# Transformer layer with windowed attention, pooling branch, routed experts, layer norms

A Trainium2 kernel in Tile, and a series of changes to it. Each change is traced through the code, then its result is given.

The kernel computes local attention with sinks, a gated pooling branch, an output projection with layer norm, a routed expert layer and a final layer norm. Most fp32 matmul operands are split by `split` into a high part on `act` and a low remainder on `dve`, and `mm3` adds three matmuls in PSUM. Raw expert weights, their split pairs and other large tiles share tag "b" of pool `big`, which has `NBIG` = 20 slots. `SEQ` lists the expert chunks in order, with chunks 4 and 5 of a block after chunks 0 to 3 of the next, and `LOADS` lists each distinct weight chunk once. `load_to` issues weight loads on `sp`, `w_split` makes the pairs, `chunk` multiplies them on `pe`, and the body enters `tc.manual_schedule()`, so each engine takes its instructions in the order of the code.

## The inputs

The reference program's inputs, by name, type and shape:

~~~text
x: float32 [1, 1024, 1024]
w_in: float32 [1, 1024, 3328]
b_in: float32 [1, 3328]
w_pool_mix: float32 [1, 4, 128, 128]
b_pool_mix: float32 [1, 4, 128]
pool_scale: float32 [1, 512]
attn_sink: float32 [1, 8]
w_pool_br: float32 [1, 512, 1024]
w_attn_br: float32 [1, 512, 1024]
w_o: float32 [1, 1024, 1024]
ln1_g: float32 [1, 1024]
ln1_b: float32 [1, 1024]
w_router_group: float32 [1, 1024, 4]
b_router_group: float32 [1, 4]
w_router_expert: float32 [1, 1024, 32]
b_router_expert: float32 [1, 32]
w_gate: float32 [1, 32, 1024, 512]
w_up: float32 [1, 32, 1024, 512]
w_down: float32 [1, 32, 512, 1024]
ln2_g: float32 [1, 1024]
ln2_b: float32 [1, 1024]
~~~

## The kernel

This version passes the check below. Parts that the changes do not touch are left out, as marked.

~~~python
import math
from contextlib import ExitStack
import numpy as np
import concourse.bass as bass
import concourse.tile as tile
from concourse import mybir
from concourse.bass import ds
from concourse._compat import with_exitstack
F32 = mybir.dt.float32
F32R = mybir.dt.float32r
BF = mybir.dt.bfloat16
I32 = mybir.dt.int32
AF = mybir.ActivationFunctionType
ALU = mybir.AluOpType
AX = mybir.AxisListType
PSUM = bass.MemoryType.PSUM
DRAM = bass.MemoryType.DRAM
S = 1024
D = 1024
NT = S // 128
KT = D // 128
HD = 64
NH = 8
NKV = 2
NG = 4
EPG = 8
NE = 32
DE = 512
ALPHA = 2.0 ** 0.25
EPS = 1e-5
OVF_MAX = 32
FIXED = 4
NV = NE - FIXED
CAPS = [128] * 7 + [96] * 9 + [64] * 12
RANKS = S + 128
NBIG = 20
def f(ap):
    return ap.bitcast(F32)
# ... lines 39 to 45 left out
):
# ... lines 47 to 56 left out
    const = ctx.enter_context(tc.tile_pool(name="const", bufs=1))
    big = ctx.enter_context(tc.tile_pool(name="big", bufs=NBIG))
    dram = ctx.enter_context(tc.tile_pool(name="dram", bufs=1, space=DRAM))
    ctx.enter_context(tc.manual_schedule())
    def bigtile(shape, dt, name):
        return big.tile(shape, dt, name=name, tag="b")
    def bcast(ap, n, parts=128):
        return bass.AP(tensor=ap.tensor, offset=ap.offset, ap=[[0, parts], [1, n]])
    x1d = dram.tile([S + 128, D], F32, name="x1d")
    accd = dram.tile([S + 128, D], F32, name="accd")
    tabd = dram.tile([RANKS * NE, 2], I32, name="tabd")
    ident = const.tile([128, 128], F32, name="ident")
    identb = const.tile([128, 128], BF, name="identb")
    maskb = const.tile([128, 2, 128], BF, name="maskb")
    sinkb = const.tile([128, NH], F32, name="sinkb")
    nsinkb = const.tile([128, NH], F32, name="nsinkb")
    def split(hi, lo, src):
        act.activation(hi, src, AF.Copy)
        dve.tensor_sub(lo, src, f(hi))
    def split_new(name, raw):
        hi, lo = [bigtile(list(raw.shape), F32R, name + a) for a in "hl"]
        split(hi, lo, raw)
        return hi, lo
    def mm3(ps, lhs, rhs, first, last):
        (lh, ll), (rh, rl) = lhs, rhs
        pe.matmul(ps, lh, rh, start=first, stop=False)
        pe.matmul(ps, lh, rl, start=False, stop=False)
        pe.matmul(ps, ll, rh, start=False, stop=last)
    HALF = [slice(0, 512), slice(512, 1024)]
    xh = [bigtile([128, 2, S], F32R, f"xh{j}") for j in range(4)]
    xl = [bigtile([128, 2, S], F32R, f"xl{j}") for j in range(4)]
    def xpair(k, sl):
        return xh[k // 2][:, k % 2, sl], xl[k // 2][:, k % 2, sl]
    pa = ExitStack()
    attc = pa.enter_context(tc.tile_pool(name="attc", bufs=1, reuse_waits="tile"))
    attp = pa.enter_context(tc.tile_pool(name="attw", bufs=1, reuse_waits="tile"))
    pap = pa.enter_context(tc.tile_pool(name="pap", bufs=1, space=PSUM, reuse_waits="tile"))
    xs = [bigtile([128, 2, D], F32, f"x{j}") for j in range(4)]
    def load_x(i):
        sp.dma_start(xs[i // 2][:, i % 2, :], x[i * 128:(i + 1) * 128])
# ... lines 97 to 103 left out
    bq = attc.tile([128, 768], F32, name="bq")
    sp.dma_start(bq, bcast(b_in[512:1280], 768))
    rope = attc.tile([128, NT, 2, HD], F32, name="rope")
# ... lines 107 to 109 left out
    maskf = attp.tile([128, 2, 128], F32, name="maskf", tag="pl", bufs=3)
    sp.dma_start(maskf, c_mask)
    sp.dma_start(sinkb, bcast(attn_sink, NH))
    bch = const.tile([128, 20], F32, name="bch")
# ... lines 114 to 120 left out
    def transpose_x(i):
        for kk in range(2):
            tag, bufs = (("s", 2), (f"pT{i % 2}", 1))[kk]
            ps = pap.tile([128, 4, 128], F32, name="xT", tag=tag, bufs=bufs)
            for c in range(4):
                k = 4 * kk + c
                pe.transpose(ps[:, c, :], xs[i // 2][:, i % 2, k * 128:(k + 1) * 128], ident)
            for c in range(2):
                j = 2 * kk + c
                split(xh[j][:, :, i * 128:(i + 1) * 128], xl[j][:, :, i * 128:(i + 1) * 128],
                      ps[:, 2 * c:2 * c + 2, :])
    def rope_apply(t, i, n, tmp):
        tv = t.rearrange("p (h a d) -> p h a d", h=n, a=2)
        sv = tmp.rearrange("p (h a d) -> p h a d", h=n, a=2)
        th = t.rearrange("p (h d) -> p h d", h=n)
        for a in range(2):
            pool.tensor_mul(sv[:, :, a, :], tv[:, :, 1 - a, :],
                            rope[:, i, 1, a * 32:(a + 1) * 32][:, None, :].to_broadcast([128, n, 32]))
        pool.tensor_mul(th, th, rope[:, i, 0, :][:, None, :].to_broadcast([128, n, HD]))
        pool.tensor_add(t, t, tmp)
    KV, KD = {}, {}
    def kv_proj(i):
        ps = pap.tile([128, 256], F32, name="kvp", tag="mt"[i % 2])
        for k in range(KT):
            mm3(ps, xpair(k, slice(i * 128, (i + 1) * 128)), (wkvh[:, k, :], wkvl[:, k, :]),
                k == 0, k == KT - 1)
        kv = attp.tile([128, 256], F32, name="kv", bufs=2)
        dve.tensor_add(kv, ps, bq[:, 512:768])
        tmp = attp.tile([128, 128], F32, name="ktmp", tag="tmpa")
        rope_apply(kv[:, 0:128], i, NKV, tmp)
        KV[i] = kv
    def kv_split(i):
        kv = KV[i]
        for h in range(NKV):
            split(vS[0][:, i, h, h * 64:(h + 1) * 64], vS[1][:, i, h, h * 64:(h + 1) * 64],
                  kv[:, 128 + h * 64:128 + (h + 1) * 64])
        kd = attp.tile([128, 2, NKV, 2, HD], F32R, name="kd", tag="ph", bufs=3)
        krv = kv[:, 0:128].rearrange("p (h d) -> p h d", h=NKV)
        for r in range(2):
            act.activation(kd[:, 0, :, r, :], krv, AF.Copy)
        for r in range(2):
            dve.tensor_sub(kd[:, 1, :, r, :], krv, f(kd[:, 0, :, r, :]))
        KD[i] = kd
    def k_transpose(i):
        ps = pap.tile([128, 2, NKV, 128], F32, name="kTp", tag="o")
        for a in range(2):
            for h in range(NKV):
                pe.transpose(ps[:, a, h, :], f(KD[i][:, a, h].rearrange("p r d -> p (r d)")), ident)
        for a in range(2):
            act.activation(kT[a][:, :, i * 128:(i + 1) * 128], ps[:, a], AF.Copy)
# ... lines 171 to 179 left out
    QS, QH, QP = {}, {}, {}
    def q_proj(i, k):
        if k == 0:
            QP[i] = pap.tile([128, 512], F32, name="qp", tag="m")
        mm3(QP[i], xpair(k, slice(i * 128, (i + 1) * 128)),
            (wqh[k // 4][:, k % 4, :], wql[k // 4][:, k % 4, :]), k == 0, k == KT - 1)
        if k == KT - 1:
            q = attp.tile([128, 512], F32, name="q")
            dve.tensor_add(q, QP[i], bq[:, 0:512])
            tmp = attp.tile([128, 512], F32, name="qtmp", tag="tmpa")
            rope_apply(q, i, NH, tmp)
            QP[i] = q
    def q_split(i):
        qh = attp.tile([128, NH, 2, HD], F32R, name="qh")
        split(qh[:, :, 0, :], qh[:, :, 1, :], QP[i].rearrange("p (h d) -> p h d", h=NH))
        QH[i] = qh
    def q_transpose(i, hh):
        if hh == 0:
            QS[i] = attp.tile([128, NH, 128], F32R, name="qs", bufs=2)
        ps = pap.tile([128, 4, 128], F32, name="qTp", tag="t")
        for c in range(4):
            h = 4 * hh + c
            pe.transpose(ps[:, c, :], f(QH[i][:, h].rearrange("p r d -> p (r d)")), ident)
        act.activation(QS[i][:, 4 * hh:4 * hh + 4, :], ps, AF.Copy)
    SC, PR, ST, PT, OP, RS = {}, {}, {}, {}, {}, {}
    def krange(b):
        return max(b - 1, 0), min(b + 1, NT - 1)
    def score(n):
# ... lines 208 to 211 left out
        ps = pap.tile([128, 384], F32, name="sc", tag="s", bufs=2)
# ... lines 213 to 219 left out
        if h == 0:
            ST[b] = attp.tile([128, 4, NH], F32, name="st", bufs=3)
# ... lines 222 to 226 left out
    def exps(n):
        b, h = divmod(n, NH)
        k0, k1 = krange(b)
        nk = k1 - k0 + 1
        ps, st = SC[n], ST[b]
        p = attp.tile([128, 384], F32, name="p", bufs=2)
        act.activation(p[:, :nk * 128], ps[:, :nk * 128], AF.Exp, bias=st[:, 1, h:h + 1],
                       scale=HD ** -0.5, accum_out=st[:, 2, h:h + 1])
        PR[n] = p
    def p_transpose(n):
        b, h = divmod(n, NH)
        g = h % 4
        k0, k1 = krange(b)
        for kt in range(k1 - k0 + 1):
            if g == 0:
                PT[kt] = pap.tile([128, 4, 128], F32, name="pT", tag=f"pT{kt}")
            pe.transpose(PT[kt][:, g, :], PR[n][:, kt * 128:(kt + 1) * 128], ident)
    PS = {}
    def pv_evac(b, kv):
        k0, k1 = krange(b)
        for kt in range(k1 - k0 + 1):
            ph = attp.tile([128, 4, 128], F32R, name="ph", bufs=3)
            pl = attp.tile([128, 4, 128], F32R, name="pl", bufs=3)
            split(ph, pl, PT[kt])
            PS[b, kv, kt] = ph, pl
    def pv(b, kv, kt):
        k0, k1 = krange(b)
        if kt > k1 - k0:
            return
        if kv == 0 and kt == 0:
            OP[b] = pap.tile([128, 512], F32, name="op", tag="o")
        ph, pl = PS[b, kv, kt]
        mm3(OP[b], (vS[0][:, k0 + kt, kv, :], vS[1][:, k0 + kt, kv, :]),
            (ph.rearrange("p g q -> p (g q)"), pl.rearrange("p g q -> p (g q)")),
            kv == 0 and kt == 0, kv == 1 and kt == k1 - k0)
    def norm_a(b):
        st = ST[b]
        dve.tensor_add(st[:, 3, :], sinkb, st[:, 1, :])
        act.activation(st[:, 3, :], st[:, 3, :], AF.Exp)
    def norm_b(b):
        st = ST[b]
        dve.tensor_add(st[:, 3, :], st[:, 3, :], st[:, 2, :])
        dve.reciprocal(st[:, 3, :], st[:, 3, :])
        rx = attp.tile([128, 4, 2, HD], F32, name="rx", tag="kv", bufs=2)
        act.activation(rx, st[:, 3, :].rearrange("p (k g) -> p g k", k=2)[:, :, :, None].to_broadcast(
            [128, 4, 2, HD]), AF.Copy)
        RS[b] = rx
    def r_transpose(b):
        rp = pap.tile([128, 4, 128], F32, name="rp", tag="t")
        for g in range(4):
            pe.transpose(rp[:, g, :], RS[b][:, g].rearrange("p k d -> p (k d)"), ident)
        rs = attp.tile([128, 512], F32, name="rs", tag="kv", bufs=2)
        act.activation(rs, rp.rearrange("p g q -> p (g q)"), AF.Copy)
        RS[b] = rs
    def o_evac(b):
        o = attp.tile([128, 4, 128], F32, name="o", tag="tmpa")
        dve.tensor_mul(o.rearrange("p g q -> p (g q)"), OP[b], RS[b])
        for j in range(2):
            split(oh[j][:, :, b * 128:(b + 1) * 128], ol[j][:, :, b * 128:(b + 1) * 128],
                  o[:, 2 * j:2 * j + 2, :])
    wqh, wql = [None, None], [None, None]
    def wq_split(h, part):
        if part == 0:
            wqh[h], wql[h] = [bigtile([128, 4, 512], F32R, f"wq{a}{h}") for a in "hl"]
        sl = slice(2 * part, 2 * part + 2)
        split(wqh[h][:, sl], wql[h][:, sl], wq[h][:, sl])
# ... lines 293 to 317 left out
    LA = 2
# ... lines 319 to 322 left out
    WH = {}
    def w_prefetch(key, c0, pool_):
        raw = pool_.tile([128, KT, 128], F32, name="wraw", tag="b" if pool_ is big else "wraw")
        sp.dma_start(raw, w_in[:, c0:c0 + 128].rearrange("(k p) c -> p k c", p=128))
        WH[key] = raw
    def hl_split(key, hl=None):
        if hl is None:
            hl = bigtile([128, 2, KT, 128], F32R, "ghl")
        split(hl[:, 0], hl[:, 1], WH[key])
        WH[key] = hl
    graw, GF = [None], [None]
    def gate_fill(half, k):
        if k == 0:
            GF[0] = pap.tile([128, 512], F32, name="gf", tag="m")
        hl = WH["g", 0]
        mm3(GF[0], (hl[:, 0, k, :], hl[:, 1, k, :]), xpair(k, HALF[half]), k == 0, k == KT - 1)
        if k == KT - 1:
            act.activation(graw[0][:, half, :], GF[0], AF.Identity, bias=bch[:, 12:13])
    N = NT * NH
# ... lines 342 to 384 left out
    gp = pb.enter_context(tc.tile_pool(name="gp", bufs=1, reuse_waits="tile"))
    gpp = pb.enter_context(tc.tile_pool(name="gpp", bufs=2, space=PSUM, reuse_waits="tile"))
    pmb = gp.tile([128, 2, 4], F32, name="pmb")
    sp.dma_start(pmb[:, 0], b_pool_mix.rearrange("g p -> p g"))
    sp.dma_start(pmb[:, 1], pool_scale.rearrange("(g p) -> p g", p=128))
    cnt = gp.tile([128, 4, 16], F32, name="cnt")
    sp.dma_start(cnt, bass.AP(tensor=c_cnt.tensor, offset=c_cnt.offset, ap=[[0, 128], [1, 64]]))
    mg = {}
    def br_prefetch(s):
# ... lines 394 to 396 left out
        raw = gp.tile([128, 4, 128], F32, name="braw")
# ... lines 398 to 405 left out
    def br_split(s):
        hl_split(("b", s), gp.tile([128, 2, 4, 128], F32R, name="bhl", bufs=2))
    def channels(key, half):
        ps = gpp.tile([128, 512], F32, name="gps", bufs=3)
        hl = WH[key]
        for k in range(KT):
            mm3(ps, (hl[:, 0, k, :], hl[:, 1, k, :]), xpair(k, HALF[half]), k == 0, k == KT - 1)
        return ps
    def branch(key, act_hi, act_lo, half):
        ps = gpp.tile([128, 512], F32, name="yps", bufs=3)
        hl = WH[key]
        for g in range(4):
            mm3(ps, (hl[:, 0, g, :], hl[:, 1, g, :]),
                (act_hi[g // 2][:, g % 2, HALF[half]], act_lo[g // 2][:, g % 2, HALF[half]]),
                g == 0, g == 3)
        return ps
    UORD = (3, 2, 1, 0)
    steps = [("a", j) for j in range(8)] + [("u", j) for j in UORD] + [("p", j) for j in range(8)]
    def prefetch(s):
        kind, j = steps[s]
        w_prefetch(("g", s), {"a": 1280 + 1024, "p": 1280, "u": 0}[kind] + j * 128, gp)
    P = {}
    def pool_setup():
        raw = gp.tile([128, 4, 128], F32, name="mraw", tag="braw")
        sp.dma_start(raw, w_pool_mix.rearrange("g c d -> c g d"))
        WH["mix"] = raw
        hl_split("mix", gp.tile([128, 2, 4, 128], F32R, name="mhl"))
        P["h"] = [bigtile([128, 2, S], F32R, f"ph{j}") for j in range(2)]
        P["l"] = [bigtile([128, 2, S], F32R, f"pl{j}") for j in range(2)]
    W2 = S + 16
    def pool_window(j):
# ... lines 437 to 440 left out
        for s in range(j + 1):
            dst = gp.tile([128, W2], F32, name="wsum", bufs=2)
# ... lines 443 to 447 left out
        pooled = gp.tile([128, S], F32, name="pooled")
        dve.scalar_tensor_tensor(pooled, src[:, 8:8 + S], 1.0 / w, u[:, 8:8 + S],
                                 op0=ALU.mult, op1=ALU.subtract)
        e = gp.tile([128, 16], F32, name="edge")
# ... lines 452 to 459 left out
    def pool_mix(j):
        hl, mix = P["pooled", j], WH["mix"]
        m = gp.tile([128, S], F32, name="pooled")
        for half in range(2):
            ps = gpp.tile([128, 512], F32, name="yps", bufs=3)
            mm3(ps, (mix[:, 0, j, :], mix[:, 1, j, :]), (hl[:, 0, HALF[half]], hl[:, 1, HALF[half]]),
                True, True)
            dve.tensor_scalar(m[:, HALF[half]], ps, pmb[:, 0, j:j + 1], pmb[:, 1, j:j + 1],
                              op0=ALU.add, op1=ALU.mult)
        split(P["h"][j // 2][:, j % 2], P["l"][j // 2][:, j % 2], m)
    SG = {}
    def project(s):
        kind, j = steps[s]
        last = s + 1 == len(steps)
        if kind == "u":
            dst = gp.tile([128, W2], F32, name="u")
# ... lines 476 to 479 left out
        else:
            dst = gp.tile([128, S], F32, name="sig", bufs=2)
# ... lines 482 to 494 left out
    def combine(s):
# ... lines 496 to 503 left out
        for half in range(2):
            yps = branch(("b", s), oh if kind == "a" else P["h"], ol if kind == "a" else P["l"], half)
            if kind == "p":
                dve.tensor_mul(sig[:, HALF[half]], yps, sig[:, HALF[half]])
            for q in range(2):
                m = mg[2 * half + q][:, j, :]
                sq = sig[:, half * 512 + q * 256:half * 512 + (q + 1) * 256]
                if kind == "a":
                    dve.tensor_mul(m, yps[:, q * 256:(q + 1) * 256], sq)
                else:
                    dve.tensor_add(m, m, sq)
    wo, woh, wol = [], [], []
    def load_wo(j):
        wo.append(bigtile([128, 2, D], F32, f"wo{j}"))
        sp.dma_start(wo[j], w_o[j * 256:(j + 1) * 256].rearrange("(k p) c -> p k c", p=128))
    tri = const.tile([128, 2, 128], BF, name="tri")
    pay = const.tile([128, NT, 2, 2], I32, name="pay")
    ovc = const.tile([128, 8, NE], F32, name="ovc")
    ordc = const.tile([128, 3 * NV], F32, name="ordc")
    crow = const.tile([128, 1], F32, name="crow")
    ahot = const.tile([128, NT, NE], BF, name="ahot")
    def routing_setup():
        trif = bigtile([128, 2, 128], F32, "trif")
        sp.dma_start(trif, c_tri)
        pool.tensor_copy(tri, trif)
        sp.dma_start(pay, c_pay)
        sp.dma_start(ovc.rearrange("p j e -> p (j e)"), bcast(c_ovf, 8 * NE))
# ... lines 531 to 535 left out
        zt = bigtile([128, D], F32, "zt")
        pool.memset(zt, 0.0)
        sp.dma_start(x1d[S:S + 128], zt)
        sp.dma_start(accd[S:S + 128], zt)
    br_prefetch(0)
    br_split(0)
    for s in range(len(steps)):
        if 0 < s < len(steps) - 1:
            prefetch(s + 1)
        if s:
# ... lines 546 to 548 left out
        if s == 8:
            pool_setup()
        if s == len(steps) - 2:
            load_wo(0)
            load_wo(1)
# ... lines 554 to 560 left out
    def split_wo(j):
        hi, lo = split_new(f"wo{j}", wo[j])
        woh.append(hi)
        wol.append(lo)
    split_wo(0)
    split_wo(1)
    MS = {}
    def m_split(i, k0=0, k1=KT):
        if i not in MS:
            MS[i] = bigtile([128, 2, KT, 128], F32R, "mhl")
        hl = MS[i]
        src = mg[i // 2][:, k0:k1, (i % 2) * 128:(i % 2) * 128 + 128]
        act.activation(hl[:, 0, k0:k1], src, AF.Copy)
        (dve if i == 0 else pool).tensor_sub(hl[:, 1, k0:k1], src, f(hl[:, 0, k0:k1]))
    m_split(0, 0, 7)
    combine(len(steps) - 1)
    m_split(0, 7, 8)
    split_wo(2)
# ... lines 579 to 581 left out
    rp_ = pc.enter_context(tc.tile_pool(name="rp", bufs=1, reuse_waits="tile"))
    rpp = pc.enter_context(tc.tile_pool(name="rpp", bufs=2, space=PSUM, reuse_waits="tile"))
    ln_gb = rp_.tile([128, 2, D], F32, name="ln_gb")
    ln_g, ln_b = ln_gb[:, 0], ln_gb[:, 1]
    wr = rp_.tile([128, KT, 36], F32, name="wr")
    sp.dma_start(wr[:, :, 0:4], w_rg.rearrange("(k p) c -> p k c", p=128))
    sp.dma_start(wr[:, :, 4:36], w_re.rearrange("(k p) c -> p k c", p=128))
    br = rp_.tile([128, 36], F32, name="br")
    sp.dma_start(br[:, 0:4], bcast(b_rg, 4))
    sp.dma_start(br[:, 4:36], bcast(b_re, 32))
    rc = rp_.tile([128, 48], F32, name="rc")
# ... lines 593 to 596 left out
    def rstd_of(r, v, t):
        ti = t.bitcast(I32)
        dve.tensor_scalar(ti, v.bitcast(I32), 1, None, op0=ALU.logical_shift_right)
        dve.tensor_scalar(r.bitcast(I32), ti, -1.0, float(0x5F3759DF), op0=ALU.mult, op1=ALU.add)
        for _ in range(3):
            dve.scalar_tensor_tensor(t, r, v, r, op0=ALU.mult, op1=ALU.mult)
            dve.tensor_scalar(t, t, -0.5, 1.5, op0=ALU.mult, op1=ALU.add)
            dve.tensor_mul(r, r, t)
    XR, Z, X1 = {}, {}, {}
    def load_xr(i):
        XR[i] = rp_.tile([128, D], F32, name="xr", bufs=2)
        sp.dma_start(XR[i], x[i * 128:(i + 1) * 128])
    def out_proj(i, k0, k1):
        hl = MS[i]
        if k0 == 0:
            Z[i] = [rpp.tile([128, 512], F32, name="z", bufs=4) for _ in range(2)]
        for k in range(k0, k1):
            for half in range(2):
                mm3(Z[i][half], (hl[:, 0, k, :], hl[:, 1, k, :]),
                    (woh[k // 2][:, k % 2, HALF[half]], wol[k // 2][:, k % 2, HALF[half]]),
                    k == 0, k == KT - 1)
    def norm1(i):
        xr = XR[i]
        r = rp_.tile([128, D], F32, name="r")
        st = rp_.tile([128, 2, 6], F32, name="bnst", bufs=2)
        for half in range(2):
            dve.scalar_tensor_tensor(r[:, HALF[half]], xr[:, HALF[half]], ALPHA, Z[i][half],
                                     op0=ALU.mult, op1=ALU.add)
            dve.bn_stats(st[:, half, :], r[:, HALF[half]])
        mv = rp_.tile([128, 8], F32, name="mv", bufs=2)
        dve.bn_aggr(mv[:, 0:2], st)
        dve.tensor_scalar(mv[:, 1:2], mv[:, 1:2], EPS, None, op0=ALU.add)
        rstd_of(mv[:, 2:3], mv[:, 1:2], mv[:, 3:4])
        x1 = rp_.tile([128, D], F32, name="x1", bufs=2)
        if i == NT - 1:
            for half in range(2):
                sl = HALF[half]
                dve.tensor_scalar(x1[:, sl], r[:, sl], mv[:, 0:1], mv[:, 2:3], op0=ALU.subtract,
                                  op1=ALU.mult)
                dve.tensor_mul(x1[:, sl], x1[:, sl], ln_g[:, sl])
                dve.tensor_add(x1[:, sl], x1[:, sl], ln_b[:, sl])
        else:
            dve.scalar_tensor_tensor(mv[:, 4:5], mv[:, 0:1], -1.0, mv[:, 2:3], op0=ALU.mult, op1=ALU.mult)
            act.activation(x1, r, AF.Identity, scale=mv[:, 2:3], bias=mv[:, 4:5])
            dve.tensor_mul(x1, x1, ln_g)
            dve.tensor_add(x1, x1, ln_b)
        X1[i] = x1
    def store1(i):
        x1 = X1[i]
        sp.dma_start(x1d[i * 128:(i + 1) * 128], x1)
        acc = rp_.tile([128, D], F32, name="acc", bufs=1)
        act.activation(acc, x1, AF.Copy, scale=ALPHA)
        sp.dma_start(accd[i * 128:(i + 1) * 128], acc)
    lg = rp_.tile([128, NT, 36], F32, name="lg")
    XT1, LP = {}, {}
    def x1_transpose(i):
        XT1[i] = rp_.tile([128, KT, 128], F32, name="x1T")
        for kk in range(2):
            ps = rpp.tile([128, 4, 128], F32, name="x1Tp", bufs=2)
            for c in range(4):
                k = 4 * kk + c
                pe.transpose(ps[:, c, :], X1[i][:, k * 128:(k + 1) * 128], ident)
            act.activation(XT1[i][:, 4 * kk:4 * kk + 4, :], ps, AF.Copy)
    def logits(i):
        LP[i] = rpp.tile([128, 36], F32, name="lp", bufs=1)
        for k in range(KT):
            pe.matmul(LP[i], XT1[i][:, k, :], wr[:, k, :], start=(k == 0), stop=(k == KT - 1))
    def logits_add(i):
        dve.tensor_add(lg[:, i, :], LP[i], br)
    RT = {}
    def bc(ap, shape):
        return ap.to_broadcast(shape)
    def route_a(t0, n):
        G = lg[:, t0:t0 + n, 0:4]
        E = lg[:, t0:t0 + n, 4:36].rearrange("p t (g e) -> p t g e", g=NG)
        w = rp_.tile([128, 12, 2], F32, name="rw", bufs=1)
        o = rp_.tile([128, 8, 2, 8], F32, name="ro", bufs=1)
# ... lines 674 to 677 left out
        def col(t, s):
            return t[:, :, None].to_broadcast(s)
        def row(t, s):
            return t[:, None, :].to_broadcast(s)
        def first(d, rev, scr, m, hot, s):
            dve.scalar_tensor_tensor(scr, d, 0.0, row(rev, s), op0=ALU.is_ge, op1=ALU.mult)
            dve.tensor_reduce(m, scr, axis=AX.X, op=ALU.max)
            dve.tensor_tensor(hot, scr, col(m, s), op=ALU.is_equal)
        d4, c4, hg = o4
        d8, c8, sel, h1, h2 = o8
        dve.tensor_reduce(v[0], G, axis=AX.X, op=ALU.max)
        dve.tensor_sub(d4, G, col(v[0], s4))
        first(d4, rev4, c4, v[1], hg, s4)
        act.activation(d4, d4, AF.Exp)
        em = rp_.tile([128, 2, NG, EPG], F32, name="em", tag="em1")[:, 0:n]
        dve.tensor_mul(em, E, hg[:, :, :, None].to_broadcast([128, n, NG, EPG]))
        dve.tensor_reduce(sel, em.rearrange("p t g e -> p t e g"), axis=AX.X, op=ALU.add)
        dve.tensor_reduce(v[2], d4, axis=AX.X, op=ALU.add)
        dve.tensor_reduce(v[3], sel, axis=AX.X, op=ALU.max)
        dve.tensor_sub(d8, sel, col(v[3], s8))
        first(d8, rev8, c8, v[4], h1, s8)
        dve.scalar_tensor_tensor(sel, h1, -3.0e38, sel, op0=ALU.mult, op1=ALU.add)
        dve.tensor_reduce(v[5], sel, axis=AX.X, op=ALU.max)
        dve.tensor_sub(d8, sel, col(v[5], s8))
        dve.tensor_sub(v[6], v[5], v[3])
        act.activation(v[7], v[6], AF.Exp)
        first(d8, rev8, c8, v[8], h2, s8)
        a = rp_.tile([128, 2, 2, NG, EPG], F32, name="ah", bufs=1)[:, :, 0:n]
        for c, h in ((0, h1), (1, h2)):
# ... lines 707 to 709 left out
        dve.tensor_add(ahot[:, t0:t0 + n, :], av[:, 0], av[:, 1])
        dve.scalar_tensor_tensor(v[9], v[7], 1.0, v[2], op0=ALU.add, op1=ALU.mult)
        dve.reciprocal(v[9], v[9])
        dve.tensor_copy(pay[:, t0:t0 + n, 0, 1].bitcast(F32), v[9])
        dve.tensor_mul(pay[:, t0:t0 + n, 1, 1].bitcast(F32), v[7], v[9])
        RT[t0] = av
    def rank(t0, n):
        rk = rpp.tile([128, 2, NE], F32, name="rk", bufs=1)
        for q in range(n):
            i = t0 + q
            for t in range(i):
                pe.matmul(rk[:, q, :], tri[:, 1, :], ahot[:, t, :], start=(t == 0), stop=False)
            pe.matmul(rk[:, q, :], tri[:, 0, :], ahot[:, i, :], start=(i == 0), stop=True)
        RT[t0] = rk, RT[t0]
    def route_b(t0, n):
        rk, av = RT[t0]
        m = rp_.tile([128, 2, NE], F32, name="rm", tag="em1")[:, 0:n]
        dve.tensor_add(m, rk, eio[:, None, :].to_broadcast([128, n, NE]))
        idf = rp_.tile([128, 2, 2], F32, name="idf")
        for c in range(2):
            dve.tensor_mul(av[:, c], av[:, c], m)
            dve.tensor_reduce(idf[:, c, 0:n], av[:, c], axis=AX.X, op=ALU.add)
        idx = rp_.tile([128, 2, 2], I32, name="idx", bufs=2)
        dve.tensor_copy(idx[:, :, 0:n], idf[:, :, 0:n])
        for q in range(n):
            for c in range(2):
                pool.memset(spacer, 0.0)
                st = pool.indirect_dma_start(
                    out=tabd, out_offset=bass.IndirectOffsetOnAxis(ap=idx[:, c, q:q + 1], axis=0),
                    in_=pay[:, t0 + q, c, :], in_offset=None)
                for prev in SCAT:
                    tc.declare_no_dep(st.ins, prev.ins, reason="each row has one writer")
                SCAT.append(st)
    SCAT = []
    spacer = rp_.tile([1, 1], F32, name="spacer")
    RANK = {FIXED + q: r for q, r in enumerate(list(range(1, 7)) + [0] + list(range(7, NV)))}
    TWICE = next(p for p in RANK if RANK[p] == 0)
    ROWS = {p: CAPS[RANK[p]] if p in RANK else 128 for p in range(NE)}
    ROWS["v"] = ROWS["o"] = 128
    EXP = {p: p for p in range(FIXED)}
    BLOCKS = []
    for p in range(NE):
        BLOCKS.append((p, p))
        if p == TWICE:
            BLOCKS.append(("v", p))
    SEQ, prev = [], None
    for b, p in BLOCKS:
        SEQ += [(b, p, c) for c in range(4)] + ([prev + (4,), prev + (5,)] if prev else [])
        prev = b, p
    SEQ += [prev + (4,), prev + (5,)]
    LOADS = []
    for b, p, c in SEQ:
        if (p, c) not in LOADS:
            LOADS.append((p, c))
    W = {}
    def load_chunk(key, e):
        b, c = key
        t = bigtile([128, 2, D] if c > 3 else [128, 4, DE], F32, "we")
        if c < 4:
            src = (w_gate, w_up)[c // 2][e].rearrange("(k p) c -> p k c", p=128)[:, 4 * (c % 2):4 * (c % 2) + 4, :]
        else:
            src = w_down[e].rearrange("(k p) c -> p k c", p=128)[:, 2 * (c - 4):2 * (c - 4) + 2, :]
        sp.dma_start(t, src)
        W[key] = t
    loaded = [0]
    def load_to(n):
        while loaded[0] < min(n, len(LOADS)):
            key = LOADS[loaded[0]]
            expert(key[0])
            load_chunk(key, EXP[key[0]])
            loaded[0] += 1
    def expert(p):
        if p not in EXP:
            EXP[p] = nc.values_load(perm[0:1, RANK[p]:RANK[p] + 1], engines=[mybir.EngineType.SP], min_val=FIXED,
                                    max_val=NE - 1)
    load_xr(0)
    for i in range(NT):
        if i + 1 < NT:
            load_xr(i + 1)
            m_split(i + 1)
        load_to({0: 6, 2: 7, 4: 8, 6: 9}.get(i, 0))
        if i in (4, 6):
            route_a(i - 4, 2)
# ... lines 793 to 802 left out
        norm1(i)
        if i in (4, 6):
            route_b(i - 4, 2)
    load_to(16)
    logits(NT - 2)
    logits_add(NT - 2)
    x1_transpose(NT - 1)
# ... lines 810 to 817 left out
    slots = const.tile([128, FIXED, 2], I32, name="slots")
    sp.dma_start(slots, tabv[0:128, 0:FIXED, :])
    cn = rpp.tile([128, NE], F32, name="cn", tag="lp", bufs=1)
    for t in range(NT):
        pe.matmul(cn, tri[:, 1, :], ahot[:, t, :], start=(t == 0), stop=(t == NT - 1))
    cnf = const.tile([128, NE], F32, name="cnf")
# ... lines 824 to 826 left out
    mp = pd.enter_context(tc.tile_pool(name="mp", bufs=2, reuse_waits="tile"))
    mpp = pd.enter_context(tc.tile_pool(name="mpp", bufs=1, space=PSUM, reuse_waits="tile"))
    perm = const.tile([128, NV], I32, name="perm")
    novi = const.tile([128, 1], I32, name="novi")
    def order():
        sq = [128, NV, NV]
        key = mp.tile([128, NV], F32, name="key", bufs=1)
        dve.tensor_add(key, cnf[:, FIXED:], ordc[:, 0:NV])
        m = mp.tile(sq, F32, name="osq", tag="y")
        dve.tensor_tensor(m, key[:, None, :].to_broadcast(sq), key[:, :, None].to_broadcast(sq), op=ALU.is_gt)
        rk = mp.tile([128, NV], F32, name="rk", bufs=1)
        dve.tensor_reduce(rk, m, axis=AX.X, op=ALU.add)
        dve.tensor_tensor(m, rk[:, None, :].to_broadcast(sq), ordc[:, 2 * NV:, None].to_broadcast(sq),
                          op=ALU.is_equal)
        dve.tensor_mul(m, m, ordc[:, None, NV:2 * NV].to_broadcast(sq))
        dve.tensor_reduce(key, m, axis=AX.X, op=ALU.add)
        dve.tensor_copy(perm, key)
        OV["rk"] = rk
    OV = {}
    def overflow_setup():
        rk = OV["rk"]
        cap = mp.tile([128, NE], F32, name="cap", bufs=1)
        t = mp.tile([128, NV], F32, name="capt", bufs=1)
        pool.memset(cap[:, :FIXED], float(NE * ROWS[0]))
        pool.memset(cap[:, FIXED:], float(NE * CAPS[-1]))
        steps_ = [(q, CAPS[q - 1] - CAPS[q]) for q in range(1, NV) if CAPS[q - 1] != CAPS[q]] + [(1, ROWS["v"])]
        for q, d in steps_:
            dve.tensor_scalar(t, rk, float(q), float(NE * d), op0=ALU.is_lt, op1=ALU.mult)
            dve.tensor_add(cap[:, FIXED:], cap[:, FIXED:], t)
        ct = mp.tile([128, NE], F32, name="ct", bufs=1)
        dve.tensor_add(ct, cnf, ovc[:, 0, :])
        sh = [128, 8, NE]
        dve.tensor_add(ovc, ovc, cap[:, None, :].to_broadcast(sh))
        val = mp.tile(sh, F32, name="val", bufs=1)
        dve.tensor_tensor(val, ovc, ct[:, None, :].to_broadcast(sh), op=ALU.is_lt)
        pos = mp.tile([128, 8 * NE], F32, name="pos", bufs=1)
        vflat = val.rearrange("p j e -> p (j e)")
        dve.tensor_tensor_scan(pos, vflat, vflat, 0.0, op0=ALU.add, op1=ALU.bypass)
        dve.tensor_copy(novi, pos[:, 8 * NE - 1:])
        dve.tensor_mul(pos, pos, vflat)
        ctr = mp.tile([128, 1], F32, name="ctr", bufs=1)
        pool.memset(ctr, 1.0)
        OV.update(pos=pos, val=vflat, ctr=ctr)
    def overflow_next():
        v = mp.tile([128, 1], F32, name="ov", bufs=1)
        e = mp.tile([128, 1], I32, name="oe", bufs=1)
        ix = mp.tile([128, 1], I32, name="oix", bufs=1)
        dve.scalar_tensor_tensor(OV["val"], OV["pos"], OV["ctr"], ovc.rearrange("p j e -> p (j e)"),
                                 op0=ALU.is_equal, op1=ALU.mult, accum_out=v)
        dve.tensor_scalar(OV["ctr"], OV["ctr"], 1.0, None, op0=ALU.add)
        dve.tensor_copy(e, v)
        dve.tensor_scalar(e, e, NE - 1, None, op0=ALU.bitwise_and)
        dve.tensor_scalar(v, v, crow, None, op0=ALU.add)
        dve.tensor_copy(ix, v)
        return e, ix
    GA = 3
    XIN, XT, H, HT, IDX, WS = {}, {}, {}, {}, {}, {}
    def place(b, p):
        if p < FIXED:
            IDX[b] = slots[:, p, :]
            return
        expert(p)
        r0, n = (128 if b == "v" else 0), ROWS[b]
        IDX[b] = mp.tile([128, 2], I32, name="psl", bufs=8)
        sp.dma_start(IDX[b][:n], tabv[r0:r0 + n, ds(EXP[p], 1), :].rearrange("r o c -> r (o c)"))
    def gather(b):
        n = ROWS[b]
        XIN[b] = mp.tile([128, D], F32, name="xin", bufs=GA)
        pool.indirect_dma_start(out=XIN[b][:n], out_offset=None, in_=x1d,
                                in_offset=bass.IndirectOffsetOnAxis(ap=IDX[b][:n, 0:1], axis=0))
    def x_transpose(b):
        n = ROWS[b]
        XT[b] = mp.tile([128, 2, KT, 128], F32R, name="xinT", bufs=1)
        for kk in range(2):
            ps = mpp.tile([128, 4, 128], F32, name="xtp", bufs=2)
            for c in range(4):
                k = 4 * kk + c
                pe.transpose(ps[:, c, :n], XIN[b][:n, k * 128:(k + 1) * 128], ident[:n, :n])
            split(XT[b][:, 0, 4 * kk:4 * kk + 4, :n], XT[b][:, 1, 4 * kk:4 * kk + 4, :n], ps[:, :, :n])
    def w_split(key):
        WS[key] = split_new("we", W[key])
    GU, YP, YS = {}, {}, {}
    def chunk(b, p, c):
        wh, wl = WS[p, c]
        n = ROWS[b]
        if c < 4:
            t = c // 2
            if c % 2 == 0:
                GU[b, t] = mpp.tile([128, DE], F32, name=("gate", "up")[t])
            for k in range(4):
                kk = 4 * (c % 2) + k
                mm3(GU[b, t][:n], (XT[b][:, 0, kk, :n], XT[b][:, 1, kk, :n]), (wh[:, k, :], wl[:, k, :]),
                    kk == 0, kk == KT - 1)
        else:
            if c == 4:
                YP[b] = [mpp.tile([128, 512], F32, name="yp", bufs=2) for _ in range(2)]
            for k in range(2):
                kk = 2 * (c - 4) + k
                for half in range(2):
                    mm3(YP[b][half][:n], (HT[b][:, 0, kk, :n], HT[b][:, 1, kk, :n]),
                        (wh[:, k, HALF[half]], wl[:, k, HALF[half]]), kk == 0, kk == 3)
    def hidden(b):
        n = ROWS[b]
        sg = mp.tile([128, DE], F32, name="sg", bufs=1)
        act.activation(sg[:n], GU[b, 0][:n], AF.Silu)
        H[b] = mp.tile([128, DE], F32, name="h", bufs=1)
        dve.tensor_mul(H[b][:n], GU[b, 1][:n], sg[:n])
    def h_transpose(b):
        n = ROWS[b]
        ps = mpp.tile([128, 4, 128], F32, name="htp")
        for c in range(4):
            pe.transpose(ps[:, c, :n], H[b][:n, c * 128:(c + 1) * 128], ident[:n, :n])
        HT[b] = mp.tile([128, 2, 4, 128], F32R, name="hT")
        split(HT[b][:, 0, :, :n], HT[b][:, 1, :, :n], ps[:, :, :n])
    def finish(b):
        n = ROWS[b]
        y = mp.tile([128, D], F32, name="y")
        for half in range(2):
            act.activation(y[:n, HALF[half]], YP[b][half][:n], AF.Copy, scale=IDX[b][:n, 1:2].bitcast(F32))
        pool.indirect_dma_start(out=accd, out_offset=bass.IndirectOffsetOnAxis(ap=IDX[b][:n, 0:1], axis=0),
                                in_=y[:n], in_offset=None, compute_op=ALU.add)
    AHEAD, PLACE = 3, 6
    for q in range(2):
        place(*BLOCKS[q])
        gather(BLOCKS[q][0])
    for q in range(AHEAD):
        w_split(LOADS[q])
    x_transpose(0)
    order()
    NB = len(BLOCKS)
    ORD = {b: q for q, (b, p) in enumerate(BLOCKS)}
    for q in range(2, PLACE):
        place(*BLOCKS[q])
    for q in range(2, GA):
        gather(BLOCKS[q][0])
    first = {}
    last = {}
    for t, (b, p, c) in enumerate(SEQ):
        first.setdefault(LOADS.index((p, c)), t)
        last[LOADS.index((p, c))] = t
    SPLIT, room, q = [], [], 0
    for t, (b, p, c) in enumerate(SEQ):
        q = max(q, LOADS.index((p, c)))
        SPLIT.append(min(q + AHEAD + 1, len(LOADS)))
        room.append(NBIG - 2 * sum(last[k] >= t for k in range(SPLIT[t])) + (SPLIT[t - 1] if t else AHEAD))
    split_ = AHEAD
    for t, (b, p, c) in enumerate(SEQ):
        while split_ < SPLIT[t]:
            w_split(LOADS[split_])
            split_ += 1
        load_to(min([room[t] + SPLIT[t] - (SPLIT[t - 1] if t else AHEAD)] + room[t + 1:]))
        chunk(b, p, c)
        o = ORD[b]
        nxt = [t[0] for t in BLOCKS[o + 1:o + 1 + GA]] + [None] * GA
        if c == 3:
            hidden(b)
            if nxt[0] is not None:
                x_transpose(nxt[0])
            if o == 0:
                h_transpose(b)
            if o + PLACE < NB:
                place(*BLOCKS[o + PLACE])
            if nxt[GA - 1] is not None:
                gather(nxt[GA - 1])
            if o == 1:
                overflow_setup()
        if c == 5:
            finish(b)
            if nxt[0] is not None:
                h_transpose(nxt[0])
    ln_gb2 = bigtile([128, 2, D], F32, "ln_gb2")
    ln_g2, ln_b2 = ln_gb2[:, 0], ln_gb2[:, 1]
    sp.dma_start(ln_g2, bcast(ln2_g, D))
    sp.dma_start(ln_b2, bcast(ln2_b, D))
    epst = const.tile([128, 1], F32, name="epst")
    pool.memset(epst, EPS)
    nov = nc.values_load(novi[0:1, 0:1], min_val=0, max_val=OVF_MAX)
    with tc.For_i(0, nov, 1):
# ... lines 1005 to 1008 left out
        IDX["o"] = mp.tile([128, 2], I32, name="psl", bufs=8)
        pool.indirect_dma_start(out=IDX["o"], out_offset=None, in_=tabd,
                                in_offset=bass.IndirectOffsetOnAxis(ap=ix, axis=0))
        gather("o")
        x_transpose("o")
        for c in range(4):
            w_split(("o", c))
            chunk("o", "o", c)
        hidden("o")
        h_transpose("o")
        for c in (4, 5):
            w_split(("o", c))
            chunk("o", "o", c)
        finish("o")
    pd.close()
    lp2 = ctx.enter_context(tc.tile_pool(name="lp2", bufs=2, reuse_waits="tile"))
    R = {}
    for i in range(0, NT, 2):
        t = bigtile([128, 2, D], F32, "r2")
        for q in range(2):
            R[i + q] = t[:, q]
            sp.dma_start(R[i + q], accd[(i + q) * 128:(i + q + 1) * 128])
    def stats(i0):
        mv = lp2.tile([128, 2, 8], F32, name="mv2")
        st = lp2.tile([128, 2, 2, 6], F32, name="bnst2")
        for q in range(2):
            for c in range(2):
                dve.bn_stats(st[:, q, c, :], R[i0 + q][:, HALF[c]])
            dve.bn_aggr(mv[:, q, 0:2], st[:, q])
        v, r, t, u = mv[:, :, 1], mv[:, :, 2], mv[:, :, 3], mv[:, :, 4]
        act.activation(t, v, AF.Sqrt, bias=epst)
        dve.tensor_scalar(v, v, EPS, None, op0=ALU.add)
        dve.reciprocal(r, t)
        dve.tensor_mul(t, r, r)
        dve.tensor_mul(t, t, v)
        dve.tensor_scalar(t, t, -0.5, 1.5, op0=ALU.mult, op1=ALU.add)
        dve.tensor_mul(r, r, t)
        dve.scalar_tensor_tensor(u, mv[:, :, 0], -1.0, r, op0=ALU.mult, op1=ALU.mult)
        for q in range(2):
            act.activation(R[i0 + q], R[i0 + q], AF.Identity, scale=mv[:, q, 2:3], bias=mv[:, q, 4:5])
    def scale(i0):
        for q in range(2):
            i = i0 + q
            dve.tensor_mul(R[i], R[i], ln_g2)
            (dve if i == NT - 1 else pool).tensor_add(R[i], R[i], ln_b2)
            sp.dma_start(out[i * 128:(i + 1) * 128], R[i])
    for i0 in range(0, NT, 2):
        stats(i0)
        if i0:
            scale(i0 - 2)
    scale(NT - 2)
_INS = ['x', 'w_in', 'b_in', 'w_pool_mix', 'b_pool_mix', 'pool_scale', 'attn_sink', 'w_pool_br',
        'w_attn_br', 'w_o', 'ln1_g', 'ln1_b', 'w_router_group', 'b_router_group', 'w_router_expert',
        'b_router_expert', 'w_gate', 'w_up', 'w_down', 'ln2_g', 'ln2_b']
_OUTS = [((1, 1024, 1024), 'float32')]
def _constants():
# ... lines 1065 to 1102 left out
    r = np.arange(NV)
    c["c_ord"] = np.concatenate([NV - 1 - r, FIXED + r, r]).astype(f32)
    c["c_row"] = (S * NE + NE * p.astype(f32))[:, None].copy()
    return c
def kernel(**inputs):
# ... lines 1108 to 1115 left out
    for name, a in given.items():
        arrays[f"in_{name}_dram"] = a
        args.append(nc.dram_tensor(f"in_{name}_dram", a.shape, _mybir.dt.from_np(a.dtype), kind="ExternalInput").ap())
    for i, (shape, dtype) in enumerate(_OUTS):
        dt = _mybir.dt.from_np(np.dtype(dtype))
        args.append(nc.dram_tensor(f"out_{i}_dram", shape, dt, kind="ExternalOutput").ap())
    with _tile.TileContext(nc) as tc:
        kernel_body(tc, *args)
    r = _run(nc, [arrays], core_ids=[0])
    got = tuple(r.results[0][f"out_{i}_dram"] for i in range(len(_OUTS)))
    return got[0]
~~~

## The check

Each version is built for the chip and then run in the instruction-level simulator with its race detector on. The run must end, and the outputs must be finite and agree with the reference within bounds. A version can fail by a data race (a PSUM bank conflict among them), a semaphore race, a deadlock, NaN or inf, wrong values, a read of memory that it has not written, or a refusal by the build. The simulator fills memory that was never written with NaN and refuses most reads of bytes that still belong to an earlier tile. Tile gives a tile its slot at its first write; tiles of one tag take their slots in the order in which the code first writes them, while other ready work may be reordered; a deadlock over slots is found when the kernel is built.

## Change 1, to the kernel above

~~~diff
--- before.py
+++ after.py
@@ -803,7 +803,7 @@
         norm1(i)
         if i in (4, 6):
             route_b(i - 4, 2)
-    load_to(16)
+    load_to(15+1)
     logits(NT - 2)
     logits_add(NT - 2)
     x1_transpose(NT - 1)
@@ -945,7 +945,7 @@
             act.activation(y[:n, HALF[half]], YP[b][half][:n], AF.Copy, scale=IDX[b][:n, 1:2].bitcast(F32))
         pool.indirect_dma_start(out=accd, out_offset=bass.IndirectOffsetOnAxis(ap=IDX[b][:n, 0:1], axis=0),
                                 in_=y[:n], in_offset=None, compute_op=ALU.add)
-    AHEAD, PLACE = 3, 6
+    AHEAD, PLACE, FULL, NEAR = 3, 6, 90, 5
     for q in range(2):
         place(*BLOCKS[q])
         gather(BLOCKS[q][0])
@@ -959,10 +959,8 @@
         place(*BLOCKS[q])
     for q in range(2, GA):
         gather(BLOCKS[q][0])
-    first = {}
     last = {}
     for t, (b, p, c) in enumerate(SEQ):
-        first.setdefault(LOADS.index((p, c)), t)
         last[LOADS.index((p, c))] = t
     SPLIT, room, q = [], [], 0
     for t, (b, p, c) in enumerate(SEQ):
@@ -974,7 +972,8 @@
         while split_ < SPLIT[t]:
             w_split(LOADS[split_])
             split_ += 1
-        load_to(min([room[t] + SPLIT[t] - (SPLIT[t - 1] if t else AHEAD)] + room[t + 1:]))
+        load_to(min([room[t] + SPLIT[t] - (SPLIT[t - 1] if t else AHEAD)] + room[t + 1:] +
+                    [max(SPLIT[t] + NEAR, FULL)]))
         chunk(b, p, c)
         o = ORD[b]
         nxt = [t[0] for t in BLOCKS[o + 1:o + 1 + GA]] + [None] * GA
~~~

The change caps the expert-weight loads issued at each step at `max(SPLIT[t] + NEAR, FULL)`, drops the unused `first` table, and writes 16 as `15+1`. Two things are to be checked: whether every `W[key]` has been loaded before `w_split` reads it, and whether each capped load and split of tag "b" gets one of the `NBIG` slots without waiting on work queued behind it.

`first` was only ever filled, and `15+1` is 16, so the cap alone can alter the loads. A step of `SEQ` brings at most one new entry of `LOADS`, so `SPLIT` grows by at most one per step. The cap is never below `SPLIT[t] + 5`. The other bounds give `SPLIT[t] + 12` in ordinary blocks, and near `TWICE` the lowest `room` is 69 while `SPLIT` is 66. Entry `SPLIT[t]`, split at step t+1, is therefore loaded at step t.

Sixteen raw chunks precede the loop. The third early split peaks at 14 raw chunks and six split tiles, exactly 20. The fourth starts from 19, and its low tile waits for `chunk(0, 0, 0)`, which needs the first pair and `XT[0]`, both written earlier in the code.

An ordinary step holds 12 raw chunks and four pairs, and the next pair waits for the preceding chunk. At step 62 there are eight pairs and four raw chunks, again 20. From `SPLIT[t]` = 85 the cap leaves five raw chunks and four pairs, 13 slots. No slot wait points at work that needs the waiting tile.

Verdict: it passes the check.

Result: the version passed the check.

## Change 2, on top of change 1

~~~diff
--- before.py
+++ after.py
@@ -803,7 +803,7 @@
         norm1(i)
         if i in (4, 6):
             route_b(i - 4, 2)
-    load_to(15+1)
+    load_to(16+1)
     logits(NT - 2)
     logits_add(NT - 2)
     x1_transpose(NT - 1)
@@ -945,7 +945,7 @@
             act.activation(y[:n, HALF[half]], YP[b][half][:n], AF.Copy, scale=IDX[b][:n, 1:2].bitcast(F32))
         pool.indirect_dma_start(out=accd, out_offset=bass.IndirectOffsetOnAxis(ap=IDX[b][:n, 0:1], axis=0),
                                 in_=y[:n], in_offset=None, compute_op=ALU.add)
-    AHEAD, PLACE, FULL, NEAR = 3, 6, 90, 5
+    DEPTH, AHEAD, PLACE = 16, 2, 6
     for q in range(2):
         place(*BLOCKS[q])
         gather(BLOCKS[q][0])
@@ -959,21 +959,14 @@
         place(*BLOCKS[q])
     for q in range(2, GA):
         gather(BLOCKS[q][0])
-    last = {}
-    for t, (b, p, c) in enumerate(SEQ):
-        last[LOADS.index((p, c))] = t
-    SPLIT, room, q = [], [], 0
-    for t, (b, p, c) in enumerate(SEQ):
-        q = max(q, LOADS.index((p, c)))
-        SPLIT.append(min(q + AHEAD + 1, len(LOADS)))
-        room.append(NBIG - 2 * sum(last[k] >= t for k in range(SPLIT[t])) + (SPLIT[t - 1] if t else AHEAD))
-    split_ = AHEAD
-    for t, (b, p, c) in enumerate(SEQ):
-        while split_ < SPLIT[t]:
-            w_split(LOADS[split_])
-            split_ += 1
-        load_to(min([room[t] + SPLIT[t] - (SPLIT[t - 1] if t else AHEAD)] + room[t + 1:] +
-                    [max(SPLIT[t] + NEAR, FULL)]))
+    done = 0
+    for b, p, c in SEQ:
+        q = LOADS.index((p, c))
+        if q == done:
+            if q + AHEAD < len(LOADS):
+                w_split(LOADS[q + AHEAD])
+            done += 1
+            load_to(q + DEPTH)
         chunk(b, p, c)
         o = ORD[b]
         nxt = [t[0] for t in BLOCKS[o + 1:o + 1 + GA]] + [None] * GA
~~~

The change raises the early loads to seventeen, lowers `AHEAD` to 2, and replaces the `SPLIT`/`room` schedule with a fixed distance `DEPTH` of 16. Two things are to be checked: whether the raw chunks and the splits kept for both blocks of `TWICE` fit the `NBIG` slots of tag "b" without a circular wait, and whether seventeen loaded chunks leave slots for the first splits.

`TWICE` is 10, and entries 58 to 61 of `LOADS` are its chunks 0 to 3. `SEQ` reads them at steps 58 to 61 and again at 64 to 67 for block "v". With `DEPTH` 16 and `AHEAD` 2, step 58 ends with raw chunks 61 to 73 and the pairs 58, 59 and 60: 13 + 6 = 19 slots. Step 59 calls `w_split(LOADS[61])`. Its `hi` takes slot 20 and its `lo` waits.

Step 58's chunk frees nothing, because "v" reads entry 58 again. Raw chunk 61 needs the waiting `lo`, and raw chunks 62 to 73 need splits that come later in the tag. The three pairs need the chunks of "v", which read `XT["v"]`. Tag "xinT" has `bufs=1`, so `XT["v"]` gets its slot only after `chunk(10, 10, 3)` has read `XT[10]`. That chunk multiplies entry 61, whose `lo` has no slot. The circle is closed.

At the start, seventeen raw chunks and two early splits peak at 20 and settle at 19. `x_transpose(0)` follows, then `chunk(0, 0, 0)` frees two slots, one of them for the third split's `lo`, so that place holds.

Verdict: it deadlocks.

Result: the version deadlocked.

~~~text
DeadlockException: Deadlock detected!
Tile wel_7131 (needed by I-7133, InstTensorTensor from kernel.py::75) is waiting for a slot of tag 'b' of pool 'big' (bufs=20); all of that tag's slots are held by we_6793, we_6812, we_6830, we_6849, we_6902, we_6922, we_6954, we_6973, we_6991, we_7010, we_7063, we_7083, we_7115, weh_7059, weh_7079, weh_7111, weh_7130, wel_7060, wel_7080, wel_7112.
If the tiles on a line above must be live at the same time, raise bufs= for their tag or give some of them another tag.
  line 1114, in kernel: with _tile.TileContext(nc) as tc:
~~~

## Change 3, on top of change 1

~~~diff
--- before.py
+++ after.py
@@ -803,7 +803,7 @@
         norm1(i)
         if i in (4, 6):
             route_b(i - 4, 2)
-    load_to(15+1)
+    load_to(16)
     logits(NT - 2)
     logits_add(NT - 2)
     x1_transpose(NT - 1)
@@ -941,11 +941,16 @@
     def finish(b):
         n = ROWS[b]
         y = mp.tile([128, D], F32, name="y")
+        g = IDX[b][:n, 1:2].bitcast(F32)
         for half in range(2):
-            act.activation(y[:n, HALF[half]], YP[b][half][:n], AF.Copy, scale=IDX[b][:n, 1:2].bitcast(F32))
+            if half and b == BLOCKS[-1][0]:
+                dve.tensor_scalar(y[:n, HALF[half]], YP[b][half][:n], g, None, op0=ALU.mult)
+            else:
+                act.activation(y[:n, HALF[half]], YP[b][half][:n], AF.Copy, scale=g)
         pool.indirect_dma_start(out=accd, out_offset=bass.IndirectOffsetOnAxis(ap=IDX[b][:n, 0:1], axis=0),
                                 in_=y[:n], in_offset=None, compute_op=ALU.add)
     AHEAD, PLACE, FULL, NEAR = 3, 6, 90, 5
+    LATE = (3, 4)
     for q in range(2):
         place(*BLOCKS[q])
         gather(BLOCKS[q][0])
@@ -967,32 +972,38 @@
         q = max(q, LOADS.index((p, c)))
         SPLIT.append(min(q + AHEAD + 1, len(LOADS)))
         room.append(NBIG - 2 * sum(last[k] >= t for k in range(SPLIT[t])) + (SPLIT[t - 1] if t else AHEAD))
-    split_ = AHEAD
-    for t, (b, p, c) in enumerate(SEQ):
-        while split_ < SPLIT[t]:
-            w_split(LOADS[split_])
-            split_ += 1
+    split_ = [AHEAD]
+    def run_ahead(t):
+        while split_[0] < SPLIT[t]:
+            w_split(LOADS[split_[0]])
+            split_[0] += 1
         load_to(min([room[t] + SPLIT[t] - (SPLIT[t - 1] if t else AHEAD)] + room[t + 1:] +
                     [max(SPLIT[t] + NEAR, FULL)]))
+    for t, (b, p, c) in enumerate(SEQ):
+        if c not in LATE:
+            run_ahead(t)
         chunk(b, p, c)
         o = ORD[b]
-        nxt = [t[0] for t in BLOCKS[o + 1:o + 1 + GA]] + [None] * GA
+        nxt = [u[0] for u in BLOCKS[o + 1:o + 1 + GA]] + [None] * GA
         if c == 3:
             hidden(b)
             if nxt[0] is not None:
                 x_transpose(nxt[0])
-            if o == 0:
-                h_transpose(b)
-            if o + PLACE < NB:
-                place(*BLOCKS[o + PLACE])
+        if c == 4 and nxt[0] is not None:
+            h_transpose(nxt[0])
+        if t == 5:
+            h_transpose(0)
+        if c in LATE:
+            run_ahead(t)
+        if c == 3:
+            for u in range(o + PLACE if o else FIXED, min(o + PLACE + 1, NB)):
+                place(*BLOCKS[u])
             if nxt[GA - 1] is not None:
                 gather(nxt[GA - 1])
             if o == 1:
                 overflow_setup()
         if c == 5:
             finish(b)
-            if nxt[0] is not None:
-                h_transpose(nxt[0])
     ln_gb2 = bigtile([128, 2, D], F32, "ln_gb2")
     ln_g2, ln_b2 = ln_gb2[:, 0], ln_gb2[:, 1]
     sp.dma_start(ln_g2, bcast(ln2_g, D))
@@ -1027,35 +1038,53 @@
         for q in range(2):
             R[i + q] = t[:, q]
             sp.dma_start(R[i + q], accd[(i + q) * 128:(i + q + 1) * 128])
+    MV = {}
     def stats(i0):
-        mv = lp2.tile([128, 2, 8], F32, name="mv2")
-        st = lp2.tile([128, 2, 2, 6], F32, name="bnst2")
+        mv = lp2.tile([128, 2, 8], F32, name="mv2", bufs=4)
+        MV[i0] = mv
         for q in range(2):
+            r = R[i0 + q]
+            if i0 + q in ACT_STATS:
+                junk = lp2.tile([128, D], F32, name="junk", bufs=1)
+                act.activation(junk, r, AF.Copy, scale=1.0 / D, accum_out=mv[:, q, 0:1])
+                act.activation(mv[:, q, 4:5], mv[:, q, 0:1], AF.Copy, scale=-1.0)
+                act.activation(junk, r, AF.Square, bias=mv[:, q, 4:5], accum_out=mv[:, q, 5:6])
+                act.activation(mv[:, q, 1:2], mv[:, q, 5:6], AF.Copy, scale=1.0 / D)
+                continue
+            st = lp2.tile([128, 2, 6], F32, name="bnst2")
             for c in range(2):
-                dve.bn_stats(st[:, q, c, :], R[i0 + q][:, HALF[c]])
-            dve.bn_aggr(mv[:, q, 0:2], st[:, q])
-        v, r, t, u = mv[:, :, 1], mv[:, :, 2], mv[:, :, 3], mv[:, :, 4]
+                dve.bn_stats(st[:, c, :], r[:, HALF[c]])
+            dve.bn_aggr(mv[:, q, 0:2], st)
+    def rstd2(i0):
+        mv = MV[i0]
+        v, r, t = mv[:, :, 1], mv[:, :, 2], mv[:, :, 3]
         act.activation(t, v, AF.Sqrt, bias=epst)
-        dve.tensor_scalar(v, v, EPS, None, op0=ALU.add)
         dve.reciprocal(r, t)
-        dve.tensor_mul(t, r, r)
-        dve.tensor_mul(t, t, v)
-        dve.tensor_scalar(t, t, -0.5, 1.5, op0=ALU.mult, op1=ALU.add)
-        dve.tensor_mul(r, r, t)
-        dve.scalar_tensor_tensor(u, mv[:, :, 0], -1.0, r, op0=ALU.mult, op1=ALU.mult)
-        for q in range(2):
-            act.activation(R[i0 + q], R[i0 + q], AF.Identity, scale=mv[:, q, 2:3], bias=mv[:, q, 4:5])
+        eng = dve if i0 == NT - 2 else pool
+        eng.tensor_scalar(v, v, EPS, None, op0=ALU.add)
+        eng.tensor_mul(t, r, r)
+        eng.tensor_mul(t, t, v)
+        eng.tensor_scalar(t, t, -0.5, 1.5, op0=ALU.mult, op1=ALU.add)
+        eng.tensor_mul(r, r, t)
     def scale(i0):
         for q in range(2):
             i = i0 + q
-            dve.tensor_mul(R[i], R[i], ln_g2)
-            (dve if i == NT - 1 else pool).tensor_add(R[i], R[i], ln_b2)
+            dve.scalar_tensor_tensor(R[i], R[i], MV[i0][:, q, 0:1], ln_g2, op0=ALU.subtract, op1=ALU.mult)
+    def finish2(i0):
+        for q in range(2):
+            i = i0 + q
+            if i in DVE_B:
+                dve.scalar_tensor_tensor(R[i], R[i], MV[i0][:, q, 2:3], ln_b2, op0=ALU.mult, op1=ALU.add)
+            else:
+                act.activation(R[i], R[i], AF.Copy, scale=MV[i0][:, q, 2:3])
+                pool.tensor_add(R[i], R[i], ln_b2)
             sp.dma_start(out[i * 128:(i + 1) * 128], R[i])
+    ACT_STATS, DVE_B = (1, 3, 5), (6, 7)
     for i0 in range(0, NT, 2):
         stats(i0)
-        if i0:
-            scale(i0 - 2)
-    scale(NT - 2)
+        scale(i0)
+        rstd2(i0)
+        finish2(i0)
 _INS = ['x', 'w_in', 'b_in', 'w_pool_mix', 'b_pool_mix', 'pool_scale', 'attn_sink', 'w_pool_br',
         'w_attn_br', 'w_o', 'ln1_g', 'ln1_b', 'w_router_group', 'b_router_group', 'w_router_expert',
         'b_router_expert', 'w_gate', 'w_up', 'w_down', 'ln2_g', 'ln2_b']
~~~

The change moves `run_ahead`, `h_transpose` and `place` within the expert loop, shares the last block's scaling with `dve`, and rewrites the final layer norm across engines. Two things are to be checked: whether each `chunk` finds its `WS` and `HT` ready and tag "b" slots free up in the new order, and whether `MV` holds the right mean and reciprocal deviation when `scale` and `finish2` read it.

`run_ahead(t)` is still called once per step, in the order of t, so tag "b" keeps its order and its load bounds. Where it now follows `chunk`, entries below `SPLIT[t - 1]` are already split: up to two past the chunk's own entry in ordinary blocks, and older entries for "v". The chunk's slots are freed by earlier code than before.

`hidden(0)` writes `H[0]` at step 3, `h_transpose(0)` reads it at step 5, before `hidden(1)` at step 7 reuses the slot, and `chunk(0, 0, 4)` is step 8. Each later `h_transpose` stands one step after its `hidden` and six before its chunk 4, or two for the last block. Tag "hT" has two slots, and the tile two blocks back was last read five steps before. Blocks 4 and 5 are placed twice with the same rows.

`stats` fills columns 0 and 1 of `mv` with mean and variance, by `bn_aggr` or by `accum_out` sums scaled with `1.0 / D`. `scale` reads column 0 afterwards. `rstd2` writes column 2 before `finish2` reads it and leaves column 0 alone. `bufs=4` keeps all four `mv` tiles, and by the order of these writes and reads the result is (x − mean)·g·rstd + b.

Verdict: it passes the check.

Result: the version passed the check.
